# A two-layer conditioned trunk with attention, gating, convolution and retrieved experts

A Trainium2 kernel in raw Bass, and a series of changes to it. Each change is traced through the code, then its result is given.

A `Plan` lists stages and their phases in one order, and PE, ACT and DVE each run their own generator per stage, one `next` per phase, in that order or in the order that `later` derives from it. PE computes projections and transposes into PSUM tiles, which are guarded by `full` and `free` semaphores over three pairs of PSUM banks called duos, each a `bank` in the code, and it computes modulation vectors into `side_a` and `side_b`, which have semaphores of their own. ACT and DVE evacuate those tiles, normalise, rotate and modulate, and signal each other and PE through named counts such as `even_ready`, `qk_copied` and `mod_ready`. SP loads parameters and weight chunks, and GpSimd loads side weights and gathers expert rows. Only semaphores order one engine against another, so each wait must be met by work that does not itself stand behind that wait.

## The inputs

The reference program's inputs, by name, type and shape:

~~~text
x: float32 [1, 512, 1024]
c: float32 [1, 1024]
ctx: float32 [1, 256, 1024]
c_ctx: float32 [1024]
ada_w: float32 [2, 1024, 6144]
ada_b: float32 [2, 6144]
ev_w_in: float32 [1, 1024, 2560]
ev_w_out: float32 [1, 1024, 1024]
ev_q_gain: float32 [1, 64]
ev_k_gain: float32 [1, 64]
ev_lam: float32 [1, 4, 64]
ev_subln_g: float32 [1, 128]
ev_vnorm_g: float32 [1, 512]
ev_vnorm_b: float32 [1, 512]
ev_sgu_w: float32 [1, 4, 128, 128]
ev_sgu_b: float32 [1, 4, 128]
od_pw1_w: float32 [1, 1024, 2048]
od_pw1_b: float32 [1, 2048]
od_dw_w: float32 [1, 31, 1024]
od_dw_b: float32 [1, 1024]
od_ln_g: float32 [1, 1024]
od_ln_b: float32 [1, 1024]
od_pw2_w: float32 [1, 1024, 1024]
od_pw2_b: float32 [1, 1024]
peer_wq: float32 [2, 1024, 2048]
peer_keys: float32 [2, 8, 2, 128, 128]
peer_down: float32 [2, 16384, 1024]
peer_up: float32 [2, 16384, 1024]
~~~

## The kernel

This version passes the check below. Parts that the changes do not touch are left out, as marked.

~~~python
from contextlib import ExitStack
import numpy as np
import concourse.bass as bass
from concourse import mybir
F32 = mybir.dt.float32
U32 = mybir.dt.uint32
ALU = mybir.AluOpType
ACT = mybir.ActivationFunctionType
AX = mybir.AxisListType
P = 128
D = 1024
KD = D // P
SEQ = 512
CTX = 256
NB = SEQ // P
NT = (SEQ + CTX) // P
LAYERS = 2
EPS = 1e-6
COLS = 512
HEADS = 4
QK = 64
VD = 128
KEYS = SEQ + CTX
LAM_INIT = 0.8 - 0.6
SCALE = QK ** -0.5
GROUPS = 4
TAPS = 31
PAD = TAPS // 2
N_KEYS = 128
PH = 8
TOPK = 16
SLOTS_PER_BLOCK = PH * TOPK
N_EXPERTS = N_KEYS * N_KEYS
LOW = -3.0e38
RING = 8
LOOK = 2
HALF = P // 2
FREED = 4
ADA_CH = [0, 12]
Q_CH, K_CH, V_CH, U_CH, VG_CH = 24, 25, 26, 27, 28
OUT_CH = 29
PW1_CH = 31
PW2_CH = 35
WQ_CH = [37, 41]
KEY_CH = 45
N_CHUNKS = 46
SH1, SC1, G1, SH2, SC2, G2 = range(6)
class Tile:
    def __init__(self, parts):
        self.parts, self.bank = parts, None
class Chunk:
    def __init__(self, source, cols):
        self.source, self.cols, self.buf, self.landed, self.before, self.last_use = source, cols, None, None, None, None
class Unit:
    def __init__(self, n, layer, sec, j, by, both, row):
        self.n, self.layer, self.sec, self.j, self.by, self.both, self.row = n, layer, sec, j, by, both, row
        self.done, self.modded = 0, 0
class Stage:
    def __init__(self, kind, layer=None, b=None, name=None, tiles=None, which=None, src=None, dest=None, out_t=None,
                 mods=None, parts=None, first=None, last=None, cost=(0,)):
        self.kind, self.layer, self.b, self.name, self.tiles, self.which = kind, layer, b, name, tiles, which
# ... lines 62 to 65 left out
    def claim(self, phase, *tiles):
        self.claims.setdefault(phase, []).extend(tiles)
    def read(self, chunk, first, last, tile, part):
        self.needs.setdefault(first, []).append(chunk)
        self.dones.setdefault(last, []).append(chunk)
        chunk.last_use = (tile, part)
class Plan:
    DUOS = 3
    BUFS = 2
    SIDE = 2
    FIRST = 8
# ... lines 77 to 84 left out
    def tile(self, parts=1):
        return Tile(parts)
    def chunk(self, source, cols=(0, KD * COLS)):
        return Chunk(source, cols)
    def place(self):
        uses, fulls, n = [0] * self.DUOS, [0] * self.DUOS, 0
        last = {}
        for at, (s, phase) in enumerate(self.order):
# ... lines 93 to 98 left out
            for c in s.dones.get(phase, ()):
                last[c] = at
        gathers = [at for at, (s, phase) in enumerate(self.order) if s.kind == "gather"]
        held, landed = [None] * (self.BUFS + 1), [0] * (self.BUFS + 1)
        for at, (s, phase) in enumerate(self.order):
            for c in s.needs.get(phase, ()):
                open_to = range(self.BUFS + (last[c] < gathers[0]))
                c.buf = min(open_to, key=lambda b: last[held[b]] if held[b] else -1)
                c.before, held[c.buf] = held[c.buf], c
                landed[c.buf] += 16
                c.landed = landed[c.buf]
# ... lines 110 to 112 left out
    def take(self, name, k=1):
        before = self.counts.get(name, 0)
        self.counts[name] = before + k
        return before
    def so_far(self, name):
        return self.counts.get(name, 0)
    def unit(self, layer, sec, j, by, both=False):
        u = Unit(len(self.units), layer, sec, j, by, both, not both and sec in (G1, G2) and layer == 0)
        self.units.append(u)
        u.halves = []
        for h in range(2):
            n = 2 * u.n + h
            buf = n if n < self.FIRST else n % self.SIDE
            before = self.units[(n - self.SIDE if n >= self.FIRST + self.SIDE else n % self.FIRST) // 2] if n >= self.FIRST else None
            u.halves.append((buf, 16 * (1 + (n >= self.FIRST) * (1 + (n - self.FIRST) // self.SIDE)),
                             before and (before.by, 4 * (2 * before.made + n % 2 + 1))))
        u.made = self.made[by]
        self.made[by] += 1
        if j:
            u.done = self.take("row_ready" if u.row else "mod_ready") + 1
            self.mod_counts[layer, sec] = self.so_far("mod_ready")
        return u
    def ada(self, kind, units):
        return Stage(kind, parts=units, cost=(2,) * (len(units) + 3))
    def gate_row(self, layer, sec):
        s = Stage("gate_row", layer=layer, which=sec, cost=(2,))
        s.tile = self.tile()
        s.claim(0, s.tile)
        s.mods = self.mod_counts[layer, sec]
        self.take("row_ready")
        return s
    def front_norms(self):
        s = Stage("front_norms", cost=(2, 4, 4, 4, 4))
        s.std = self.take("std_ready")
        s.h = self.take("h_ready", NT)
        s.tile = [self.tile() for _ in range(NT)]
        for i in range(NT // 2):
            s.claim(1 + i, *s.tile[2 * i:2 * i + 2])
        return s
    def norm(self, src, dest, out_t, mods):
        s = Stage("norm", src=src, dest=dest, out_t=out_t, mods=mods, cost=(2, 4, 3) if dest else (2, 4))
        s.x_updates = self.so_far("x_updated")
        s.topk_before = self.so_far("topk_ready")
        s.mod = max(self.mod_counts[mods], self.mod_counts[mods[0], mods[1] + 1])
        s.std = self.take("std_ready")
# ... lines 158 to 160 left out
        s.tile = self.tile()
        s.claim(1, s.tile)
        if dest:
            s.back = self.tile()
# ... lines 165 to 167 left out
    def heads(self, name, tiles, source, first=False):
        s = Stage("heads", name=name, tiles=tiles, first=first, cost=(3.6, 4) * len(tiles) + (2,))
        s.ht = self.so_far("ht_ready")
        s.chunk = self.chunk(source)
        s.proj, s.turn = [self.tile() for _ in tiles], [self.tile() for _ in tiles]
        for n in range(len(tiles)):
            s.claim(2 * n, s.proj[n])
            s.claim(2 * n + (3 if n + 1 < len(tiles) else 2), s.turn[n])
        s.read(s.chunk, 0, 2 * len(tiles) - 1, s.proj[-1], 0)
        s.before, self.turned = self.turned, s.turn[-1]
        s.copied = self.take("qk_copied", len(tiles))
        s.summed = self.take("qk_summed", len(tiles))
        s.std = self.take("std_ready", len(tiles))
        s.turned = self.take("qk_rotated", len(tiles))
        s.done = self.take("qkt_ready", len(tiles))
        return s
    def values(self, tiles):
        s = Stage("values", tiles=tiles, cost=(3.6, 3.6) * len(tiles))
        s.proj = [self.tile() for _ in tiles]
        s.chunk = self.chunk(V_CH)
# ... lines 188 to 192 left out
    def gating(self, b, first=False):
        s = Stage("gating", b=b, first=first, cost=(3.6, 4, 3.6, 3.6, 3))
        s.ht = self.so_far("ht_ready")
        s.vg, s.u = self.chunk(VG_CH), self.chunk(U_CH)
        s.ut, s.vt, s.mt = self.tile(), self.tile(), self.tile()
# ... lines 198 to 208 left out
    def attend(self, b):
        s = Stage("attend", b=b, cost=tuple({"score": 4, "turn": 2.5, "out": 2.5, "end": 4}[what] for what, h in ATTEND))
        s.qkt, s.v = self.so_far("qkt_ready"), self.so_far("v_ready")
        s.score, s.turn, s.out = [[self.tile(2), self.tile(2)] for _ in range(HEADS)], [self.tile() for _ in range(HEADS)], [
            self.tile() for _ in range(HEADS)]
# ... lines 214 to 229 left out
    def project(self, b, which):
        s = Stage("project", b=b, which=which, cost=(2, 3.6, 3.6, 2.5, 3.6, 4) if which == "even" else (5, 3.6, 3.6, 4))
        s.rows = self.so_far("row_ready")
        s.tile = self.tile(2)
        s.chunks = [self.chunk((OUT_CH if which == "even" else PW2_CH) + j) for j in range(2)]
        s.left_before = self.so_far("left_ready")
        if which == "even":
            s.mixed, s.cat = self.so_far("mixed_ready"), self.so_far("cat_ready")
            s.turn = [self.tile(), self.tile()]
# ... lines 239 to 250 left out
    def conv_in(self, b):
# ... lines 252 to 254 left out
        s.out = [self.tile() for _ in range(4)]
# ... lines 256 to 261 left out
    def conv(self, b):
        s = Stage("conv", b=b, cost=(5.4,) * len(TAP_RUNS) + (5, 4))
        s.there, s.back = self.tile(), self.tile()
# ... lines 265 to 272 left out
    def select(self, layer, b):
# ... lines 274 to 276 left out
        for half in range(2):
# ... lines 278 to 280 left out
            s.q.append(self.tile(2))
            s.s.append(self.tile(2))
# ... lines 283 to 293 left out
    def gather(self, layer, b, first, last):
        s = Stage("gather", layer=layer, b=b, first=first, last=last)
        s.index = layer * NB + b
        return s
    def finish(self, layer, b):
        s = Stage("finish", layer=layer, b=b)
        s.index = layer * NB + b
        s.rows = self.so_far("row_ready")
        s.x = self.take("x_updated")
        return s
    def run(self, stage):
        for n in range(len(stage.cost)):
            self.order.append((stage, n))
    def beside(self, layer, b, makers, begun=()):
        phases = list(begun) + phases_of(makers)
        weight = [s.cost[n] + 1.0 for s, n in phases]
        total, spent, at = sum(weight), 0.0, 0
        slots = SLOTS_PER_BLOCK
        if not phases:
            self.run(self.gather(layer, b, 0, slots))
            slots = 0
        for i in range(slots):
# ... lines 316 to 320 left out
        assert at == len(phases)
        self.run(self.finish(layer, b))
    def later(self):
        order, held, single = [], [], False
        for s, phase in self.order:
            if s.kind == "gather" and s.last - s.first > 1:
                order += [item for items in held for item in items] + [(s, phase)]
                held = []
            elif s.kind == "gather":
                order.append((s, phase))
                held.append([])
# ... lines 332 to 338 left out
AHEAD = (12, 8)
SELECT_COST = (5, 5, 5, 4, 4, 4, 3)
ATTEND = [("score", 0), ("score", 1), ("turn", 0), ("out", 0), ("score", 2), ("turn", 1), ("out", 1), ("score", 3), ("turn", 2),
          ("out", 2), ("turn", 3), ("out", 3), ("end", 0)]
TAP_RUNS = [(lo, lo + 2) for lo in range(1, TAPS, 2)]
def phases_of(makers):
    stages = [make() for make in makers]
    phases = [(s, n) for s in stages for n in range(len(s.cost))]
    for late, n, after, m in (("heads", 2, "gating", 1), ("gating", 4, "attend", 0), ("attend", len(ATTEND) - 1, "project", 0)):
        moved = [item for item in phases if (item[0].kind, item[1]) == (late, n)]
        if moved and after in [s.kind for s, k in phases]:
            phases.remove(moved[0])
            at = [(s.kind, k) for s, k in phases].index((after, m))
            phases.insert(at + 1, moved[0])
    return phases
FRONT = """
k0 k1 f3 l0 u0 k2 f4 k3 u1 k4 k5 u2 k6 k7 u3 k8 k9 u4 k10 k11 u5
q0 q1 k12 u6 v0 v1 q2 u7 a0 v2 v3 u8 a1 v4 v5 u9 a2 v6 v7 u10 v8 v9 u11 v10 v11
a3 a4 a5 g0 g1 u12 a6 g2 g3 a7 a8 u13 g4 a9 a10 p0 a11 u14 a12 p1 p2 u15 u16 p3 p4 p5
n0 u17 n1 u18 n2 u19 s0 s1 u20 s2 s3 u21 s4 s5 s6 u22 s7 s8 s9 s10 s11
"""
def make_plan():
    p = Plan()
    def ffn_prep(layer, b):
        return [lambda: p.norm(("x", b), ("h2", b % 2), ("one", 0), (layer, SH2)), lambda: p.select(layer, b)]
    def even(b):
        return [lambda: p.norm(("x", b), None, ("one", 0), (0, SH1)), lambda: p.heads("q", [b + CTX // P], Q_CH),
                lambda: p.gating(b), lambda: p.attend(b), lambda: p.project(b, "even")] + ffn_prep(0, b)
    def pointwise(b):
        return [lambda: p.norm(("x", b), None, ("pair", 0), (1, SH1)), lambda: p.norm(("x", b + 1), None, ("pair", 1), (1, SH1)),
                lambda: p.conv_in(b)]
    def odd(b):
        return [lambda: p.conv(b), lambda: p.project(b, "odd")] + ffn_prep(1, b)
    first = p.ada("ada", [p.unit(0, sec, j, "pe", True) for sec in (SH1, SC1) for j in range(2)])
    norms = p.front_norms()
    p.order += [(first, 0), (first, 1), (norms, 0), (first, 2), (first, 3), (first, 4), (norms, 1), (first, 5), (first, 6),
                (norms, 2)]
    k = p.heads("k", list(range(NT)), K_CH)
    sections = [(0, G1), (0, SH2), (0, SC2), (0, G2), (1, SH1), (1, SC1), (1, G1), (1, SH2), (1, SC2), (1, G2)]
    side = p.ada("side_ada", [p.unit(layer, sec, j, "dve" if j else "pe") for layer, sec in sections for j in range(2)])
    q = p.heads("q", [CTX // P], Q_CH, first=True)
    v = p.values(list(range(NT)))
    gating, attend, project = p.gating(0, first=True), p.attend(0), p.project(0, "even")
    norm, select = [make() for make in ffn_prep(0, 0)]
    stages = {"k": k, "q": q, "v": v, "g": gating, "a": attend, "p": project, "n": norm, "s": select, "u": side, "f": norms, "l": Stage("lam")}
    for word in FRONT.split():
        p.order.append((stages[word[0]], int(word[1:])))
    begun = [(select, n) for n in range(12, len(select.cost))]
    for s in (k, q, v, gating, attend, project, norm, side, norms):
        assert [n for t, n in p.order if t is s] == list(range(len(s.cost))), s.kind
    p.beside(0, 0, even(1), begun)
    p.beside(0, 1, even(2))
    p.beside(0, 2, even(3) + pointwise(0))
    p.beside(0, 3, [lambda: p.gate_row(1, G1)] + odd(0))
    p.beside(1, 0, pointwise(2) + [lambda: p.gate_row(1, G2)] + odd(1))
    p.beside(1, 1, odd(2))
    p.beside(1, 2, odd(3))
    p.beside(1, 3, [])
    p.place()
    return p
def trunk_kernel(nc, A, out):
    plan = make_plan()
    with ExitStack() as ctx:
        def sb(name, shape, dt=F32):
            return ctx.enter_context(nc.sbuf_tensor(name, shape, dt))
        def sem(name):
            return ctx.enter_context(nc.semaphore(name))
# ... lines 406 to 422 left out
        cond_silu = sb("cond_silu", [P, 2, KD])
        rope_cos = sb("rope_cos", [P, NB, QK])
        rope_sin = sb("rope_sin", [P, NB, QK])
        gains = sb("gains", [P, 2, QK])
        subln = sb("subln", [P, VD])
        sgu_t = sb("sgu_t", [P, GROUPS, P])
# ... lines 429 to 455 left out
        psum = ctx.enter_context(nc.psum_tensor("psum", [P, 4, 2 * COLS], F32))
# ... lines 457 to 461 left out
        def eight(held):
            return held.rearrange("p (k n) -> p k n", k=KD)
# ... lines 464 to 468 left out
        ZW = SEQ + 2 * PAD
        z_t = kept[:, 0:KD * ZW].rearrange("p (k t) -> p k t", k=KD)
        def at(start, n):
            return arena[:, start:start + n]
# ... lines 473 to 483 left out
        probs = [[at(0, KEYS), at(1024, KEYS)], [at(4096, KEYS), at(6656, KEYS)]]
        lam_in = at(6144, 4 * QK).rearrange("p (a n) -> p a n", a=4)
        probs_t = at(2560, 768).rearrange("p (t n) -> p t n", t=NT)
        pq_t = at(2048, 2048).rearrange("p (g n) -> p g n", g=2 * PH)
# ... lines 488 to 498 left out
        cn_t = at(7168, 1024).rearrange("p (k n) -> p k n", k=KD)
        params = sem("params_landed")
        cond_landed, first_params = sem("cond_landed"), sem("first_params_landed")
        x_landed = sem("x_landed")
# ... lines 503 to 505 left out
        side_used = {by: sem(f"side_used_{by}") for by in ("pe", "dve")}
        side_line = {by: sem(f"side_line_{by}") for by in ("pe", "dve")}
        side_out, side_done = sem("side_out"), sem("side_done")
        full = [sem(f"psum_full{i}") for i in range(Plan.DUOS)]
        free = [sem(f"psum_free{i}") for i in range(Plan.DUOS)]
        act_step, dve_step = sem("act_step"), sem("dve_step")
        S = {n: sem(n) for n in (
            "raw_ready", "even_ready", "odd_ready", "half_ready", "mixed_ready",
            "std_ready", "h_ready", "ht_ready", "h2_ready", "row_ready", "mod_ready", "qk_copied", "qk_summed", "qk_rotated",
            "qkt_ready", "v_ready", "u_ready", "var_ready", "vn_ready", "max_ready", "exp_ready",
# ... lines 516 to 525 left out
        N_PARAMS = 11
        def half(r):
            return slice(r * HALF, (r + 1) * HALF)
        def modulated(s):
            return h_pair[:, :, s.out_t[1] * P:(s.out_t[1] + 1) * P] if s.out_t[0] == "pair" else h_t
        def line_of(u):
            return [h2[:, 1, 0:COLS], h2[:, 1, COLS:D], at(6656, COLS), at(7168, COLS)][u.n] if u.n < len(lines) else lines[u.n % len(lines)]
        def gated(s):
            return (first_u, first_vn) if s.first else (u_tile, vn_tile)
        orders = {"pe": plan.order, "others": plan.later()}
        def run_phases(functions, order):
            running = {}
            for s, phase in orders[order]:
                if s.kind not in functions:
                    continue
                if phase == 0:
                    running[s] = functions[s.kind](s)
                next(running[s], None)
        block = ctx.enter_context(nc.Block())
        @block.sync
        def _(sp):
            sp.dma_start(cond[:], A["cond"]).then_inc(cond_landed, 16)
            sp.dma_start(ident[:], A["ident"]).then_inc(first_params, 16)
            sp.dma_start(ident_half[:], A["ident_half"]).then_inc(first_params, 16)
            sp.dma_start(ada_bias[:], A["ada_bias"]).then_inc(first_params, 16)
            def load_chunk(n):
                c = plan.chunks[n]
                if c.before:
                    t, part = c.before.last_use
                    sp.wait_ge(full[t.bank], t.full_after[part])
                elif c.buf == Plan.BUFS:
                    sp.wait_ge(side_used["pe"], 4 * 4)
                lo, hi = c.cols
                sp.dma_start(buffers[c.buf].rearrange("p k n -> p (k n)")[:, 0:hi - lo],
                             A["chunks"][c.source, :, lo:hi]).then_inc(landed[c.buf], 16)
            sp.dma_start(ctx_x, A["ctx"].rearrange("(t p) n -> p t n", p=P)).then_inc(x_landed, 16)
            sp.dma_start(x[:], A["x"].rearrange("(t p) n -> p t n", p=P)).then_inc(x_landed, 16)
            sp.dma_start(iota16[:], A["iota16"]).then_inc(params, 16)
            sp.dma_start(rope_cos[:], A["rope_cos"]).then_inc(params, 16)
            sp.dma_start(rope_sin[:], A["rope_sin"]).then_inc(params, 16)
            sp.dma_start(gains[:], A["gains"].partition_broadcast(P)).then_inc(params, 16)
            sp.dma_start(lam_in[:], A["lam"].partition_broadcast(P)).then_inc(params, 16)
            sp.dma_start(subln[:], A["subln"].partition_broadcast(P)).then_inc(params, 16)
            sp.dma_start(vn_gain[:], A["vn_gain"].partition_broadcast(P)).then_inc(params, 16)
            sp.dma_start(sgu_t[:], A["sgu_t"]).then_inc(params, 16)
            sp.dma_start(sgu_bias[:], A["sgu_bias"]).then_inc(params, 16)
            sp.dma_start(taps[:], A["taps"]).then_inc(params, 16)
            sp.dma_start(conv_par[:], A["conv_par"]).then_inc(params, 16)
            sp.wait_ge(side_landed[5], 16)
            for n in range(len(plan.chunks)):
                load_chunk(n)
            n_out = 0
            for s, _ in plan.order:
                if s.kind == "finish" and s.layer == LAYERS - 1:
                    sp.wait_ge(S["x_updated"], s.x + 1)
                    sp.dma_start(out[s.b * P:(s.b + 1) * P, :], x[:, s.b, :]).then_inc(stored, 16)
                    n_out += 1
            sp.wait_ge(stored, 16 * n_out)
        @block.gpsimd
        def _(pool):
            for u in plan.units:
                if u.n == 1:
                    pool.wait_ge(x_landed, 32)
                for h, (buf, there, before) in enumerate(u.halves):
                    if before:
                        pool.wait_ge(side_used[before[0]], before[1])
                    pool.dma_start(side_bufs[buf].rearrange("p k n -> p (k n)"),
                                   A["chunks"][ADA_CH[u.layer] + 2 * u.sec + u.j, :, h * 2048:(h + 1) * 2048]).then_inc(side_landed[buf], 16)
            pool.wait_ge(side_done, len(plan.units))
            t, part = plan.last_extra.last_use
            pool.wait_ge(full[t.bank], t.full_after[part])
            table = A["experts"]
            for s, _ in plan.order:
                if s.kind != "gather" or s.first:
                    continue
                base = s.index * SLOTS_PER_BLOCK
                for n in range(SLOTS_PER_BLOCK):
                    if n % (SLOTS_PER_BLOCK // 2) == 0:
                        pool.wait_ge(S["topk_ready"], 2 * s.index + 2 * n // SLOTS_PER_BLOCK + 1)
                    k = n % RING
                    pool.wait_ge(slots_free, FREED * (base + n + 1))
                    pool.indirect_dma_start(
                        out=ring[:, k, :], out_offset=None, in_=table,
                        in_offset=bass.IndirectOffsetOnAxis(ap=expert[:, s.b % 2, n:n + 1], axis=0),
                    ).then_inc(slot_landed[k], 16)
        @block.scalar
        def _(act):
            steps = [0]
            def step(ins):
                steps[0] += 1
                ins.then_inc(act_step, 1)
                act.wait_ge(act_step, steps[0])
            def tile_ap(t, n):
                return psum[:, t.bank, 0:n]
            def await_tile(t, part=-1):
                act.wait_ge(full[t.bank], t.full_after[part])
            def evacuate(dst, t, src, name):
                await_tile(t)
                step(act.activation(dst, src, ACT.Copy))
                act.sem_inc(free[t.bank], 1)
                act.sem_inc(S[name], 1)
# ... lines 627 to 630 left out
            def signal(name, ins):
                ins.then_inc(S[name], 1)
            def ada(s):
                n = len(s.parts)
                for i in range(n + 3):
                    if i >= 3 and s.parts[i - 3].row:
                        u = s.parts[i - 3]
                        act.wait_ge(side_out, u.n + 1)
                        row = g1_row if u.sec == G1 else g2_row
                        step(act.activation(row[:, u.j * COLS:(u.j + 1) * COLS], side_b, ACT.Copy))
                        act.sem_inc(side_done, 1)
                        if u.j:
                            act.sem_inc(S["row_ready"], 1)
                    if i < n and s.parts[i].by == "pe":
                        u = s.parts[i]
                        act.wait_ge(side_used["pe"], 8 * (u.made + 1))
                        if u.n >= len(lines):
                            act.wait_ge(side_out, u.n - len(lines) + 1)
                        act.activation(line_of(u), side_a, ACT.Copy).then_inc(side_line["pe"], 1)
                    yield
            def front_norms(s):
                act.wait_ge(x_landed, 32)
                act.wait_ge(consts, 4)
                for t in range(NT):
                    src = ctx_x[:, t, :] if t < CTX // P else x[:, t - CTX // P, :]
                    ins = act.activation(front_h[t], src, ACT.Square, accum_out=sumsq[:, t:t + 1])
                step(ins)
                signal("std_ready", act.activation(std[:, 0:NT], sumsq[:, 0:NT], ACT.Sqrt, bias=eps[:], scale=1.0 / D))
                yield
                yield
                act.wait_ge(S["mod_ready"], 2)
                for t in range(0, NT, 2):
                    await_tile(s.tile[t])
                    shift, scale = (ctx_mod[:, SH1], ctx_mod[:, SC1]) if t < CTX // P else (mod[:, 0, SH1], mod[:, 0, SC1])
                    for k in range(KD):
                        ins = act.activation(ht_all[:, t, k, :], tile_ap(s.tile[t], D)[:, k * P:(k + 1) * P], ACT.Identity,
                                             bias=shift[:, k:k + 1], scale=scale[:, k:k + 1])
                    step(ins)
                    act.sem_inc(free[s.tile[t].bank], 1)
                    act.sem_inc(S["even_ready"], 1)
                    yield
            def lam(s):
                act.wait_ge(params, 16 * N_PARAMS)
                act.wait_ge(lam_sum, 1)
                act.activation(inv_sum[:, 0, :], sumsq[:, 0:2], ACT.Exp).then_inc(lam_exp, 1)
                act.wait_ge(lam_exp, 1)
                yield
            def gate_row(s):
                if s.which == G2:
                    act.wait_ge(sums_read, s.layer * NB)
                evacuate(g1_row[:] if s.which == G1 else g2_row[:], s.tile, tile_ap(s.tile, 1024), "row_ready")
                yield
# ... lines 683 to 710 left out
            def heads(s):
                def turned(n):
                    tok = s.tiles[n]
                    dst = k_t[:, :, tok * P:(tok + 1) * P] if s.name == "k" else q_t
                    evacuate(dst, s.turn[n], tile_ap(s.turn[n], 512).rearrange("p (h n) -> p h n", h=HEADS), "qkt_ready")
                for n in range(len(s.tiles)):
                    yield
                    if s.turned + n:
                        act.wait_ge(S["qk_rotated"], s.turned + n)
                    evacuate(qk_raw, s.proj[n], tile_ap(s.proj[n], 512), "raw_ready")
                    signal("qk_copied", act.activation(qk_sq, qk_raw, ACT.Square))
                    act.wait_ge(S["qk_summed"], s.summed + n + 1)
                    signal("std_ready", act.activation(std[:], sumsq[:], ACT.Sqrt, bias=eps[:], scale=1.0 / QK))
                    if n:
                        turned(n - 1)
                    yield
                turned(len(s.tiles) - 1)
                yield
            def values(s):
                for n, tok in enumerate(s.tiles):
                    yield
                    evacuate(v_all[:, tok, :], s.proj[n], tile_ap(s.proj[n], 512), "v_ready")
                    yield
# ... lines 734 to 808 left out
                def exponent(half):
                    act.wait_ge(S["cand_ready"], s.top + half + 1)
                    bv = best_v[:, 4 * half:4 * half + 4, :]
                    signal("gate_exp", act.activation(bv, bv, ACT.Exp))
# ... lines 813 to 827 left out
            def gather(s):
                base = s.index * SLOTS_PER_BLOCK
                for n in range(s.first, s.last):
                    k = n % RING
                    act.wait_ge(dots_ready, base + n + 1)
                    step(act.activation(acts[:, k:k + 1], dots[:, k:k + 1], ACT.Gelu))
                    step(act.activation(shares_of[:, k:k + 1], acts[:, k:k + 1], ACT.Copy, scale=gate[:, s.b % 2, n:n + 1]))
                    act.activation(diag[:, k, :], ident_half[:], ACT.Copy, scale=shares_of[:, k:k + 1]).then_inc(diag_ready, 1)
                yield
            run_phases({"ada": ada, "side_ada": ada, "front_norms": front_norms, "lam": lam, "norm": norm, "heads": heads, "values": values, "gate_row": gate_row, "gating": gating, "attend": attend,
                        "project": project, "conv_in": conv_in, "conv": conv, "select": select, "gather": gather}, "others")
        @block.vector
        def _(dve):
            steps = [0]
            def issue(ins):
                steps[0] += 1
                ins.then_inc(dve_step, 1)
            def settle():
                dve.wait_ge(dve_step, steps[0])
            def step(ins):
                issue(ins)
                settle()
            def signal(name, ins):
                ins.then_inc(S[name], 1)
            def bc(ap, shape):
                return ap.to_broadcast(shape)
            def tile_ap(t, n):
                return psum[:, t.bank, 0:n]
            dve.memset(eps[:], EPS).then_inc(consts, 1)
            dve.memset(zero_row[:], 0.0).then_inc(consts, 1)
            dve.memset(ones[:], 1.0).then_inc(consts, 1)
            dve.memset(cond_wide, 0.0).then_inc(consts, 1)
            dve.wait_ge(first_params, 48)
            dve.tensor_tensor(chosen[:], ident_half[:, 0:2], ident_half[:, 32:34], ALU.add).then_inc(consts, 1)
            def front_norms(s):
                dve.wait_ge(S["std_ready"], s.std + 1)
                step(dve.reciprocal(rstd[:, 0:NT], std[:, 0:NT]))
                for t in range(NT):
                    src = ctx_x[:, t, :] if t < CTX // P else x[:, t - CTX // P, :]
                    signal("h_ready", dve.tensor_scalar(front_h[t], src, rstd[:, t:t + 1], None, ALU.mult))
                yield
                yield
                for t in range(1, NT, 2):
                    dve.wait_ge(S["mod_ready"], 2)
                    tile = s.tile[t]
                    dve.wait_ge(full[tile.bank], tile.full_after[0])
                    shift, scale = (ctx_mod[:, SH1], ctx_mod[:, SC1]) if t < CTX // P else (mod[:, 0, SH1], mod[:, 0, SC1])
                    for k in range(KD):
                        issue(dve.tensor_scalar(ht_all[:, t, k, :], tile_ap(tile, D)[:, k * P:(k + 1) * P], scale[:, k:k + 1],
                                                shift[:, k:k + 1], ALU.mult, ALU.add))
                    settle()
                    dve.sem_inc(free[tile.bank], 1)
                    dve.sem_inc(S["odd_ready"], 1)
                    yield
            def lam(s):
                dve.wait_ge(params, 16 * N_PARAMS)
                lam_prod = at(7424, 2 * QK).rearrange("p (a n) -> p a n", a=2)
                step(dve.tensor_tensor(lam_prod, lam_in[:, 0:4:2, :], lam_in[:, 1:4:2, :], ALU.mult))
                dve.tensor_reduce(sumsq[:, 0:2], lam_prod, AX.X, ALU.add).then_inc(lam_sum, 1)
                step(dve.tensor_scalar(subln[:], subln[:], 1.0 - LAM_INIT, None, ALU.mult))
                dve.wait_ge(lam_exp, 1)
                step(dve.scalar_tensor_tensor(out=neg_lam[:], in0=inv_sum[:, 0, 1:2], scalar=-LAM_INIT, in1=inv_sum[:, 0, 0:1],
                                              op0=ALU.add, op1=ALU.subtract))
                yield
            def ada(s):
                n = len(s.parts)
                for i in range(n + 3):
                    if i >= 3 and not s.parts[i - 3].row:
                        u = s.parts[i - 3]
                        dve.wait_ge(side_out, u.n + 1)
                        sums = side_b[:, 0:8].rearrange("p (k c) -> p c k", c=2)
                        cols = slice(u.j * 4, u.j * 4 + 4)
                        for dst, c in ((ctx_mod, 1), (mod[:, u.layer], 0)):
                            if c == 0 or u.both:
                                issue(dve.scalar_tensor_tensor(out=dst[:, u.sec, cols], in0=sums[:, c, :],
                                                               scalar=1.0 if u.sec in (SC1, SC2) else 0.0,
                                                               in1=ada_bias[:, u.layer, u.sec, cols], op0=ALU.add, op1=ALU.add))
                        settle()
                        dve.sem_inc(side_done, 1)
                        if u.j:
                            dve.sem_inc(S["mod_ready"], 1)
                    if i < n and s.parts[i].by == "dve":
                        u = s.parts[i]
                        line = line_of(u)
                        if u.n >= len(lines):
                            dve.wait_ge(side_out, u.n - len(lines) + 1)
                        for h, (buf, there, before) in enumerate(u.halves):
                            dve.wait_ge(side_landed[buf], there)
                            for k in range(KD // 2):
                                weight, scale = side_bufs[buf][:, k, :], cond_silu[:, 0, 4 * h + k:4 * h + k + 1]
                                if h + k == 0:
                                    ins = dve.tensor_scalar(line, weight, scale, None, ALU.mult)
                                else:
                                    ins = dve.scalar_tensor_tensor(out=line, in0=weight, scalar=scale, in1=line,
                                                                   op0=ALU.mult, op1=ALU.add)
                                step(ins)
                            dve.sem_inc(side_used["dve"], 4)
                        dve.sem_inc(side_line["dve"], 1)
                    yield
            def norm(s):
# ... lines 928 to 931 left out
                yield
                dve.wait_ge(full[s.tile.bank], s.tile.full_after[0])
                dve.wait_ge(S["mod_ready"], s.mod)
                dst = modulated(s)
                layer, sec = s.mods
                for k in range(KD // 2, KD):
                    issue(dve.tensor_scalar(dst[:, k, :], psum[:, s.tile.bank, k * P:(k + 1) * P], mod[:, layer, sec + 1, k:k + 1],
                                            mod[:, layer, sec, k:k + 1], ALU.mult, ALU.add))
                settle()
                dve.sem_inc(S["half_ready"], 1)
                yield
            def heads(s):
                if not s.before:
                    dve.wait_ge(params, 16 * N_PARAMS)
                for n, tok in enumerate(s.tiles):
                    yield
                    dve.wait_ge(S["qk_copied"], s.copied + n + 1)
                    v8 = qk_raw.rearrange("p (g n) -> p g n", n=QK)
                    signal("qk_summed", dve.tensor_reduce(sumsq[:], qk_sq.rearrange("p (g n) -> p g n", n=QK), AX.X, ALU.add))
                    dve.wait_ge(S["std_ready"], s.std + n + 1)
                    step(dve.reciprocal(rstd[:], std[:]))
                    step(dve.tensor_tensor(v8, v8, rstd[:, :, None].to_broadcast([P, 8, QK]), ALU.mult))
                    gain = gains[:, 0 if s.name == "q" else 1, None, :].to_broadcast([P, 8, QK])
                    rot = qk_rot.rearrange("p (g n) -> p g n", n=QK)
                    t = s.turn[n - 1] if n else s.before
                    if t:
                        dve.wait_ge(full[t.bank], t.full_after[0])
                    if tok < CTX // P:
                        signal("qk_rotated", dve.tensor_tensor(rot, v8, gain, ALU.mult))
                        yield
                        continue
                    b = tok - CTX // P
                    step(dve.tensor_tensor(v8, v8, gain, ALU.mult))
                    issue(dve.tensor_tensor(rot, v8, rope_cos[:, b, None, :].to_broadcast([P, 8, QK]), ALU.mult))
                    halves = qk_raw.rearrange("p (g a r f) -> p g a r f", a=2, r=2, f=QK // 4)
                    other = qk_sq.rearrange("p (g a r f) -> p g a r f", a=2, r=2, f=QK // 4)
                    sines = rope_sin[:, b, :].rearrange("p (a r f) -> p a r f", a=2, r=2)
                    for r in range(2):
                        issue(dve.tensor_tensor(other[:, :, :, r, :], halves[:, :, :, 1 - r, :],
                                                sines[:, None, :, r, :].to_broadcast([P, 8, 2, QK // 4]), ALU.mult))
                    settle()
                    signal("qk_rotated", dve.tensor_tensor(qk_rot, qk_rot, qk_sq, ALU.add))
                    yield
                yield
# ... lines 976 to 1191 left out
        def _(pe):
            def claim(t):
                if t.frees_before:
                    pe.wait_ge(free[t.bank], t.frees_before)
# ... lines 1196 to 1234 left out
            def ada(s):
                def out(u):
                    pe.wait_ge(side_line[u.by], u.made + 1)
                    pe.wait_ge(consts, 5)
                    if u.n:
                        pe.wait_ge(side_done, u.n)
                    line = line_of(u)
                    if u.row:
                        for g in range(4):
                            pe.matmul(side_b[:, g * P:(g + 1) * P], ada_bias[:, u.layer, u.sec, 4 * u.j + g:4 * u.j + g + 1].to_broadcast([P, P]),
                                      ident[:], start=g == 0, stop=False, skip_group_check=True)
                        ins = pe.matmul(side_b, ones[:] if u.by == "dve" else chosen[:, 0:1].to_broadcast([P, P]), line, start=False, stop=True,
                                        skip_group_check=True)
                    else:
                        for g in range(4):
                            ins = pe.matmul(side_b[:, 2 * g:2 * g + 2], line[:, g * P:(g + 1) * P], ones[:, 0:2] if u.by == "dve" else chosen[:],
                                            start=True, stop=True)
                    ins.then_inc(side_out, 1)
                n = len(s.parts)
                pe.wait_ge(cond_act, 2)
                for i in range(n + 3):
                    if i < n and s.parts[i].by == "pe":
                        u = s.parts[i]
                        if u.made:
                            pe.wait_ge(side_line["pe"], u.made)
                        for h, (buf, there, before) in enumerate(u.halves):
                            pe.wait_ge(side_landed[buf], there)
                            for k in range(KD // 2):
                                pe.matmul(side_a[32 * k:32 * (k + 1), :], cond_wide[:, 4 * h + k, :], side_bufs[buf][:, k, :], start=h == 0,
                                          stop=h == 1).then_inc(side_used["pe"], 1)
                    if 2 <= i < n + 2:
                        out(s.parts[i - 2])
                    yield
            def front_norms(s):
                for t in range(NT):
                    if t % 2 == 0:
                        yield
                    pe.wait_ge(S["h_ready"], s.h + t + 1)
                    turn(s.tile[t], front_h[t], KD)
                yield
# ... lines 1275 to 1279 left out
            def tile_of(t):
                return psum[:, t.bank, :]
# ... lines 1282 to 1290 left out
            def heads(s):
                def turned(n):
                    pe.wait_ge(S["qk_rotated"], s.turned + n + 1)
                    turn(s.turn[n], qk_rot, HEADS)
                if s.ht:
                    pe.wait_ge(S["ht_ready"], s.ht)
                for n in range(len(s.tiles)):
                    if s.name == "k":
                        pe.wait_ge(S["odd_ready"] if s.tiles[n] % 2 else S["even_ready"], s.tiles[n] // 2 + 1)
                    yield from linear(s.proj[n], 0, ht_all[:, s.tiles[n]] if s.name == "k" or s.first else h_t, s.chunk)
                    if n:
                        turned(n - 1)
                    yield
                turned(len(s.tiles) - 1)
                yield
            def values(s):
                for n, tok in enumerate(s.tiles):
                    yield from linear(s.proj[n], 0, ht_all[:, tok], s.chunk)
                    yield
            def gating(s):
# ... lines 1311 to 1316 left out
                pe.wait_ge(S["vn_ready"], s.vn + 1)
                pe.wait_ge(params, 16 * N_PARAMS)
                claim(s.mt)
                for g in range(GROUPS):
# ... lines 1321 to 1437 left out
def layouts(np_, i):
    def chunked(w):
        return w.reshape(KD, P, -1, COLS).transpose(2, 1, 0, 3).reshape(-1, P, KD * COLS)
# ... lines 1441 to 1451 left out
    def blocks(a):
        return a.reshape(NB, P, -1).transpose(1, 0, 2)
    def columns(a):
        return a.reshape(-1, KD, P).transpose(2, 0, 1)
    return {
        "x": i["x"][0], "ctx": i["ctx"][0],
        "cond": columns(np_.stack([i["c"][0], i["c_ctx"]])),
        "ident": np_.eye(P, dtype=f), "ident_half": np_.tile(np_.eye(P // 2, dtype=f), (2, 1)),
        "iota16": np_.tile(np_.arange(TOPK, dtype=f), (P, 1)),
# ... lines 1461 to 1471 left out
def kernel(**inputs):
# ... lines 1473 to 1477 left out
    for name, a in laid.items():
        a = np.ascontiguousarray(a)
        arrays[f"in_{name}"] = a
        aps[name] = nc.dram_tensor(f"in_{name}", a.shape, mybir.dt.from_np(a.dtype), kind="ExternalInput").ap()
    out = nc.dram_tensor("out_x", (SEQ, D), F32, kind="ExternalOutput").ap()
# ... lines 1483 to 1486 left out
~~~

## The check

Each version is built for the chip and then run in the instruction-level simulator with its race detector on. The run must end, and the outputs must be finite and agree with the reference within bounds. A version can fail by a data race (a PSUM bank conflict among them), a semaphore race, a deadlock, NaN or inf, wrong values, a read of memory that it has not written, or a refusal by the build. The simulator fills memory that was never written with NaN and refuses most reads of bytes that still belong to an earlier tile.

## Change 1, to the kernel above

~~~diff
--- before.py
+++ after.py
@@ -881,7 +881,8 @@
                     yield
             def lam(s):
                 dve.wait_ge(params, 16 * N_PARAMS)
-                lam_prod = at(7424, 2 * QK).rearrange("p (a n) -> p a n", a=2)
+                dve.wait_ge(S["even_ready"], 2)
+                lam_prod = qk_raw[:, 0:2 * QK].rearrange("p (a n) -> p a n", a=2)
                 step(dve.tensor_tensor(lam_prod, lam_in[:, 0:4:2, :], lam_in[:, 1:4:2, :], ALU.mult))
                 dve.tensor_reduce(sumsq[:, 0:2], lam_prod, AX.X, ALU.add).then_inc(lam_sum, 1)
                 step(dve.tensor_scalar(subln[:], subln[:], 1.0 - LAM_INIT, None, ALU.mult))
@@ -941,8 +942,6 @@
                 dve.sem_inc(S["half_ready"], 1)
                 yield
             def heads(s):
-                if not s.before:
-                    dve.wait_ge(params, 16 * N_PARAMS)
                 for n, tok in enumerate(s.tiles):
                     yield
                     dve.wait_ge(S["qk_copied"], s.copied + n + 1)
~~~

The change moves `lam_prod` from `at(7424, 2 * QK)` to the first columns of `qk_raw`, adds an `even_ready` wait to DVE `lam`, and drops the `params` wait from DVE `heads`. Two things are to be checked: whether `gains` has landed before the first DVE `heads` phase reads it, and whether `qk_raw` is free of `heads` data from `lam`'s write until its reduce has finished.

In DVE, `k0` only reaches the first `yield`. `k1` reads `gains` before the `params` wait of `l0`. But `k1` first waits for `qk_copied` 1, which ACT gives after evacuating `proj[0]`, and PE computes `proj[0]` from the K chunk once that has landed. SP issues that chunk after all eleven `params` DMAs. It has 128 partitions on both sides, so by the Trainium skill's page "DMA: Bandwidth & Descriptors" it uses all 16 engines, and each engine's +1 lands only after that engine's earlier writes. The chunk's full count therefore covers `gains`. `rope_cos` is first read in `k5`, after `l0` has waited for `params`.

DVE writes `lam_prod` after `k1`, where it waited for `qk_copied`, so ACT's `Square` has read `qk_raw`. DVE's own last read of `v8` precedes the eight operations and `settle()` of `f3`. `even_ready` 2 comes from ACT's `f3`, which needs nothing from `l0`.

The next writer is ACT's evacuation in `k3`. ACT's `l0` stands before it and waits for `lam_sum` 1, which the finished reduce gives. Both reads find their own data.

Verdict: it passes the check.

Result: the version passed the check.

## Change 2, on top of change 1

~~~diff
--- before.py
+++ after.py
@@ -866,7 +866,6 @@
                     src = ctx_x[:, t, :] if t < CTX // P else x[:, t - CTX // P, :]
                     signal("h_ready", dve.tensor_scalar(front_h[t], src, rstd[:, t:t + 1], None, ALU.mult))
                 yield
-                yield
                 for t in range(1, NT, 2):
                     dve.wait_ge(S["mod_ready"], 2)
                     tile = s.tile[t]
@@ -942,6 +941,8 @@
                 dve.sem_inc(S["half_ready"], 1)
                 yield
             def heads(s):
+                if not s.before:
+                    dve.wait_ge(params, 16 * N_PARAMS)
                 for n, tok in enumerate(s.tiles):
                     yield
                     dve.wait_ge(S["qk_copied"], s.copied + n + 1)
~~~

The change removes one of the two bare yields in DVE `front_norms`, so each odd tile is handled one phase earlier, and puts the `params` wait back into DVE `heads`. Two things are to be checked: whether `mod_ready` can reach 2 while DVE waits for it in `norms` phase 1, and whether PE can fill each odd `s.tile[t]` without work that DVE issues later.

DVE alone raises `mod_ready`, in `ada`, for units with `u.j` set. The four units of `first` have `j` 0, 1, 0, 1, and phase `i` handles `s.parts[i - 3]`. So phase 4 brings the count to 1 and phase 6 brings it to 2. `p.order` places `(norms, 1)` between `(first, 4)` and `(first, 5)`. With one bare `yield` left, phase 0 of `front_norms` ends there, and phase 1 enters the loop and executes `dve.wait_ge(S["mod_ready"], 2)` at a count of 1. The second increment stands behind this wait in DVE's own stream.

PE's `norms` phase 1 turns `tile[0]` and `tile[1]` once `h_ready` is 2, and DVE gave all six of those in phase 0. Filling the odd tile is not the obstacle, since the `mod_ready` wait precedes the `full` wait.

The other engines then stop as well. PE's `(first, 5)` calls `out` for unit 3 and needs `side_done` 3, while DVE has given 2 and owes the third in its own `(first, 5)`. ACT waits for `mod_ready` 2 in `norms` phase 2. The restored `params` wait is never reached, and no engine can move.

Verdict: it deadlocks.

Result: the version deadlocked.

~~~text
DeadlockException: Deadlock detected!
simulate(): machine quiescent with 37 timeline(s) still parked — deadlock:
  core 0 I-11924: parked on SemWait { wait: SyncWait { sync_type: semaphore, id: 140, ant_name: Some("mod_ready"), wait_mode: sem_ge_imm, wait_value: Some(2), wait_reg: None }, receive_overhead_ns: 11 }
  core 0 I-18937: parked on DeviceAcquire { device: Engine { engine: PE, component: WAIT_STAGE }, role: OTHER, parts: DeviceParts { mask: 65535, mode: 0 } }
  core 0 I-18937: parked on SemWait { wait: SyncWait { sync_type: semaphore, id: 121, ant_name: Some("side_done"), wait_mode: sem_ge_imm, wait_value: Some(3), wait_reg: None }, receive_overhead_ns: 29 }
  core 0 I-18938: parked on DeviceAcquire { device: Engine { engine: PE, component: WAIT_STAGE }, role: OTHER, parts: DeviceParts { mask: 65535, mode: 0 } }
[cut]
~~~

## Change 3, to the kernel above

~~~diff
--- before.py
+++ after.py
@@ -539,8 +539,8 @@
                 if s.kind not in functions:
                     continue
                 if phase == 0:
-                    running[s] = functions[s.kind](s)
-                next(running[s], None)
+                    running[s.kind] = functions[s.kind](s)
+                next(running[s.kind], None)
         block = ctx.enter_context(nc.Block())
         @block.sync
         def _(sp):
~~~

The change keys the `running` generators in `run_phases` by `s.kind` instead of by the stage object. Two things are to be checked: whether the `heads` stages `k` and `q` in `FRONT` each advance their own generator through `q0 q1 k12 q2`, and whether no two stages of one kind overlap in the orders that `beside` and `later` build, the `begun` phases of `select` included.

`FRONT` reads `q0 q1 k12 u6 v0 v1 q2`, and `k` and `q` both have kind `"heads"`. At `q0` the phase is 0, so `running["heads"]` becomes the generator of `q`. The generator of `k`, advanced through `k11`, is dropped. The word `k12` then advances `q` a third time, which runs the body of `q2`, and the last phase of `k` never runs on any engine.

On PE that lost phase is `turned(5)`, which fills `k.turn[5]`. In its place PE runs `turned(0)` of `q` and waits for `qk_rotated` at `s.turned + n + 1`, which is 7, since `k` took six counts. DVE gave those six by `k11`.

The seventh belongs to DVE's `q1`. There `n` is 0, so `t = s.before`, which is `k.turn[-1]`, and `dve.wait_ge(full[t.bank], t.full_after[0])` counts on the fill just dropped. PE's next fill of that bank stands behind its own wait for `qk_rotated`. PE waits for DVE and DVE for PE.

As for `select`, `begun` comes first in `phases`, so its remaining phases precede any new `select`. The fault is in `heads`.

Verdict: it deadlocks.

Result: the version deadlocked.

~~~text
DeadlockException: Deadlock detected!
simulate(): machine quiescent with 12 timeline(s) still parked — deadlock:
  Core 0: PE waits for DVE, DVE waits for PE.
  Core 0: PE is stuck at I-19145 (EventSemaphore, just before kernel.py:1199): qk_rotated (Sem143) is 6 and must be >= 7. DVE I-12139 (TensorTensor, kernel.py:973) would add 1, but comes 4 instructions after I-12133, where DVE is stuck; 3 more instructions would add to it.
  Core 0: DVE is stuck at I-12133 (TensorTensor, kernel.py:964): psum_full0 (Sem122) is 6 and must be >= 7. PE I-19187 (Matmult, kernel.py:1333) would add 1, but comes 34 instructions after I-19145, where PE is stuck; 82 more instructions would add to it.
[cut]
~~~

## Change 4, to the kernel above

~~~diff
--- before.py
+++ after.py
@@ -142,7 +142,7 @@
         self.take("row_ready")
         return s
     def front_norms(self):
-        s = Stage("front_norms", cost=(2, 4, 4, 4, 4))
+        s = Stage("front_norms", cost=(2, 4, 4, 4))
         s.std = self.take("std_ready")
         s.h = self.take("h_ready", NT)
         s.tile = [self.tile() for _ in range(NT)]
@@ -352,7 +352,7 @@
             phases.insert(at + 1, moved[0])
     return phases
 FRONT = """
-k0 k1 f3 l0 u0 k2 f4 k3 u1 k4 k5 u2 k6 k7 u3 k8 k9 u4 k10 k11 u5
+k0 k1 f3 u0 k2 k3 u1 k4 k5 u2 k6 k7 u3 k8 k9 u4 k10 k11 u5
 q0 q1 k12 u6 v0 v1 q2 u7 a0 v2 v3 u8 a1 v4 v5 u9 a2 v6 v7 u10 v8 v9 u11 v10 v11
 a3 a4 a5 g0 g1 u12 a6 g2 g3 a7 a8 u13 g4 a9 a10 p0 a11 u14 a12 p1 p2 u15 u16 p3 p4 p5
 n0 u17 n1 u18 n2 u19 s0 s1 u20 s2 s3 u21 s4 s5 s6 u22 s7 s8 s9 s10 s11
~~~

The change shortens the `front_norms` cost to four phases and takes `f4` and `l0` out of `FRONT`. Two things are to be checked: whether four phases carry the ACT and DVE generators through all `NT` tiles, so that `even_ready` and `odd_ready` reach the counts PE `heads` awaits, and whether `neg_lam` and the scaled `subln` are still produced before their readers run.

ACT and DVE pass two bare yields, so they handle tiles 0 and 1 in phase 2, tiles 2 and 3 in phase 3, and tiles 4 and 5 in phase 4. PE, with one leading yield, fills tiles 4 and 5 in phase 3. With four phases PE still fills them, but nobody reads or frees them. `even_ready` and `odd_ready` end at 2, while `k8` needs `even_ready` 3.

The missing `free` is met sooner. Claims run `tile[0]` to `tile[3]`, `proj[0]` at `k0`, `tile[4]` and `tile[5]` at `f3`, `proj[1]` at `k2`, `turn[0]` at `k3`. With the `DUOS = 3` banks taken in turn, the third, sixth and ninth claims share one: `tile[2]`, `tile[4]`, `turn[0]`. PE needs two frees there before `turned(0)`, and ACT has given one, for `tile[2]`. In `k3` ACT calls `turned(0)` and waits for that bank's third fill, which PE makes only after its claim. ACT's next `free` follows that evacuation, so each waits for the other.

Without `l0`, `neg_lam` is never written and `subln` never scaled, but `attend` comes later.

Verdict: it deadlocks.

Result: the version deadlocked.

~~~text
DeadlockException: Deadlock detected!
simulate(): machine quiescent with 15 timeline(s) still parked — deadlock:
  Core 0: PE waits for ACT, ACT waits for PE.
  Core 0: PE is stuck at I-18977 (Matmult, kernel.py:1199): psum_free2 (Sem127) is 1 and must be >= 2. ACT I-4526 (EventSemaphore, just before kernel.py:624) would add 1, but comes 1 instruction after I-4524, where ACT is stuck; 62 more instructions would add to it.
  Core 0: ACT is stuck at I-4524 (Activation, kernel.py:624): psum_full2 (Sem124) is 2 and must be >= 3. PE I-18980 (Matmult, kernel.py:1199) would add 1, but comes 3 instructions after I-18977, where PE is stuck; 83 more instructions would add to it.
[cut]
~~~

## Change 5, to the kernel above

~~~diff
--- before.py
+++ after.py
@@ -657,7 +657,6 @@
                 step(ins)
                 signal("std_ready", act.activation(std[:, 0:NT], sumsq[:, 0:NT], ACT.Sqrt, bias=eps[:], scale=1.0 / D))
                 yield
-                yield
                 act.wait_ge(S["mod_ready"], 2)
                 for t in range(0, NT, 2):
                     await_tile(s.tile[t])
~~~

The change removes one of the two bare yields in ACT `front_norms`, so ACT handles each even tile one phase earlier. Two things are to be checked: whether `mod_ready` reaches 2 without any ACT work placed after `norms` phase 1, and whether PE can fill each even `s.tile[t]` without a `free` or other signal that ACT gives only after its earlier `await_tile`.

`mod_ready` reaches 2 in DVE's `(first, 6)`, which waits for `side_out` 4. PE's `out` for unit 3, in `(first, 5)`, needs `side_line["pe"]` 4 and `side_done` 3. ACT copies the four lines in `(first, 0)` to `(first, 3)`, all before `(norms, 1)`. The units have `both` set, so `row` is false and ACT does nothing in `(first, 4)` to `(first, 6)`. DVE's `(norms, 1)` is a bare yield, so both counts arrive while ACT waits.

ACT now handles `tile[0]`, `tile[2]`, `tile[4]` in phases 1, 2, 3. For `tile[0]` its instruction order is unchanged, as nothing of ACT's lay between `(norms, 1)` and `(norms, 2)`. Before `tile[2]`, PE can need only frees of `tile[0]`, given already, and `tile[1]`, which DVE gives in `(norms, 2)` from `mod_ready` and `full`.

Before `tile[4]`, PE claims `proj[0]` and needs `even_ready` 1. ACT has freed `tile[0]` and `tile[2]` and evacuates `proj[0]` in `k1`. DVE frees `tile[3]` in `f3`, after a `k0` that needs only `params` from SP and a `k1` that needs only ACT's `k1`. Phase 4 finds nothing left in ACT's generator, which returns, and `next(..., None)` accepts that.

Verdict: it passes the check.

Result: the version passed the check.
